# A change to a kernel

A Trainium2 kernel in raw Bass. Each change is traced through the code before it is run; then its result is given, and at the end why.

## The inputs

From the reference program:

~~~python
D_MODEL = 1024
BATCH = 1
SEQ = 256
DEPTH = 2
SB_HEAD_DIM = 64
SB_HEADS = D_MODEL // 128
SB_WIDTH = SB_HEADS * SB_HEAD_DIM
SB_BLOCK = 128
SSM_GROUP = 16
SSM_WIDTH = D_MODEL // 4
SSM_GROUPS = SSM_WIDTH // SSM_GROUP
SSM_STATE = 64
SSM_DT_MIN = 1e-3
SSM_DT_MAX = 1e-1
SSM_MAX_RE = -1e-4
CONV_WIDTH = D_MODEL // 4
CONV_K = 3
N_BRANCH = 3
IN_SIZES = (SB_WIDTH, SB_WIDTH, SB_WIDTH, SSM_WIDTH, CONV_WIDTH, CONV_WIDTH, CONV_WIDTH, N_BRANCH * D_MODEL)
IN_COLS = sum(IN_SIZES)
IN_SPLITS = [sum(IN_SIZES[:i + 1]) for i in range(len(IN_SIZES) - 1)]
FF_DIM = 7 * D_MODEL // 2
N_EXPERTS = 8
TOP_K = 2
N_DENSE = (DEPTH + 1) // 2
N_MOE = DEPTH // 2
EPS = 1e-6
kernel_name = 'hybrid_sb_s5_shortconv_moe_trunk'
~~~

The reference program's inputs, by name, type and shape:

~~~text
x: float32 [1, 256, 1024]
norm_mix: float32 [2, 1024]
w_in: float32 [2, 1024, 5632]
ssm_lambda_re: float32 [2, 16, 64]
ssm_lambda_im: float32 [2, 16, 64]
ssm_log_dt: float32 [2, 16]
ssm_b_re: float32 [2, 16, 64, 16]
ssm_b_im: float32 [2, 16, 64, 16]
ssm_c_re: float32 [2, 16, 16, 64]
ssm_c_im: float32 [2, 16, 16, 64]
ssm_d: float32 [2, 256]
ssm_w_glu: float32 [2, 256, 256]
conv_w: float32 [2, 3, 256]
w_br_a: float32 [2, 512, 1024]
w_br_b: float32 [2, 256, 1024]
w_br_c: float32 [2, 256, 1024]
w_out: float32 [2, 1024, 1024]
norm_ffn: float32 [2, 1024]
dense_w_gate: float32 [1, 1024, 3584]
dense_w_up: float32 [1, 1024, 3584]
dense_w_down: float32 [1, 3584, 1024]
moe_w_router: float32 [1, 1024, 8]
moe_w_gate: float32 [1, 8, 1024, 3584]
moe_w_up: float32 [1, 8, 1024, 3584]
moe_w_down: float32 [1, 8, 3584, 1024]
final_norm: float32 [1024]
~~~

## The kernel

This version passes the check below. Parts that the changes do not touch are left out, as marked.

~~~python
import math
import concourse.bass as bass
from concourse import mybir
from contextlib import ExitStack
def trunk_kernel(nc, x, gain_mix, w_in, lam_re, lam_im, log_dt, b_re, b_im, c_re, c_im, ssm_d, w_glu,
                 conv_w, w_br_a, w_br_b, w_br_c, w_out, gain_ffn, dense_gate, dense_up, dense_down,
                 w_router, moe_gate, moe_up, moe_down, gain_final, out):
    F32 = mybir.dt.float32
    F32R = mybir.dt.float32r
    I32 = mybir.dt.int32
    BF16 = mybir.dt.bfloat16
    ALU = mybir.AluOpType
    ACT = mybir.ActivationFunctionType
    AX = mybir.AxisListType
    P = 128
    L = x.shape[0]
    D = x.shape[1]
    DEPTH = w_in.shape[0]
    KT = D // P
# ... lines 20 to 23 left out
    QW = w_br_a.shape[1]
    HEADS = QW // DH
    HB = 4
# ... lines 27 to 33 left out
    FT = UC // P
# ... lines 35 to 62 left out
    UNROLLED = NE - 1
# ... lines 64 to 96 left out
        kind = BLOCKS[n - 2][0]
# ... lines 98 to 123 left out
    def unit_of(kind, t):
        if kind in ("q", "k", "v", "u", "h", "b", "c"):
            return f"{kind}{t}"
        if kind in ("gA", "gB", "gC", "wo") and t % 2 == 0:
            return f"{kind}{t // 2}"
        return None
    STEPS = [("q", 0), ("q", 1), ("k", 0), ("k", 1), ("v", 0), ("v", 1), ("z", 0), ("bbT", 0),
             ("u", 0), ("softplus", 0), ("h", 0), ("b", 0), ("c", 0), ("tail", 0)]
    BU_AFTER = [0, 1, 3, 4, 6, 7, 9, 10]
    YS_AFTER = [3, 4, 6, 7, 9, 10, 12, 13]
    for t in range(2 * KT):
# ... lines 135 to 139 left out
        if t == 3:
            STEPS.append(("softplus", 1))
# ... lines 142 to 149 left out
        if t == 14:
            STEPS.append(("gelu", 0))
    STEPS.append(("glu", 0))
    STEPS += [("gB", t) for t in range(KT)]
    STEPS += [("wo", t) for t in range(KT)]
    GROUPS = [("in", t) for t in range(KT * TT // 4)]
    NOT_WORK = ("z", "softplus", "tail", "attend", "ys", "gelu")
    for l in range(DEPTH):
# ... lines 158 to 160 left out
        if l == 0:
            GROUPS += [("dense", t) for t in range(NHC * FT)]
# ... lines 163 to 167 left out
    class Group:
        def __init__(self, key):
            self.n = INDEX[key]
            self.bank = self.n % WB
            self.done = self.n + 1
    routed = nc.dram_tensor("routed", [CAND * SLOTS, D], F32).ap()
    ctx = ExitStack()
    with ctx:
        def sb(name, shape, dt=F32):
            return ctx.enter_context(nc.sbuf_tensor(name, shape, dt))
        def sem(name):
            return ctx.enter_context(nc.semaphore(name))
# ... lines 180 to 186 left out
        hT = sb("hT", [P, KT, L])
# ... lines 188 to 193 left out
        rstd = sb("rstd", [P, L])
        gains = sb("gains", [P, 2 * DEPTH, KT])
        lam = sb("lam", [P, 2, DEPTH * SJ])
        logdt = sb("logdt", [P, DEPTH * SJ])
        bias = sb("bias", [P, 2])
        slot_no = sb("slot_no", [P, SLOTS])
        dskip = sb("dskip", [P, DEPTH, CT])
        convw = sb("convw", [P, DEPTH, 3, CT])
        small = sb("small", [P, 16, DEPTH * SJ])
# ... lines 203 to 209 left out
        sig = sb("sig", [P, 2, L])
# ... lines 211 to 217 left out
        qT = carve(QW // P * L).rearrange("p (t n) -> p t n", n=L)
        kT = carve(QW // P * L).rearrange("p (t n) -> p t n", n=L)
        v = carve(TT * QW).rearrange("p (t n) -> p t n", n=QW)
        AW = L + P
        attn = carve(HB * AW).rearrange("p (h n) -> p h n", n=AW)
# ... lines 223 to 236 left out
        xnT = merged
        x_in = arena[:, 0:TT * D].rearrange("p (t n) -> p t n", n=D)
        at[0] = 0
        hid = carve(2 * L).rearrange("p (b n) -> p b n", b=2)
        x_parts = [xs[:, q * KT * L:(q + 1) * KT * L].rearrange("p (k n) -> p k n", n=L) for q in range(2)]
# ... lines 242 to 277 left out
        counts = carve(NE)
        listf = carve(CAND + 3)
        total = carve(NE)
        sumsq = carve(TT)
        assert at[0] <= MERGED_AT
# ... lines 283 to 288 stand in the diff
        y_late = ring2[:, 0, :].rearrange("p (t n) -> p t n", n=D)
        acc = ctx.enter_context(nc.psum_tensor("acc", [P, 4, 512], F32))
        ssm_y = ctx.enter_context(nc.psum_tensor("ssm_y", [P, CT, L], F32))
        work = ctx.enter_context(nc.psum_tensor("work", [P, WB, 512], F32))
        attn_z = acc[:, :, 0:AW]
# ... lines 294 to 297 left out
        work_done = sem("work_done")
# ... lines 299 to 305 left out
        h_ready = sem("h_ready")
        sum_ready = sem("sum_ready")
        sq_ready = sem("sq_ready")
        rstd_ready = sem("rstd_ready")
        xn_ready = sem("xn_ready")
# ... lines 311 to 337 left out
        gelu_in = sem("gelu_in")
        gelu_out = sem("gelu_out")
        glu_ready = sem("glu_ready")
        yb_ready = sem("yb_ready")
        sig_ready = sem("sig_ready")
# ... lines 343 to 348 stand in the diff
        br_full = sem("br_full")
        down_done = sem("down_done")
        xs_hi_ready = sem("xs_hi_ready")
        xs_ready = sem("xs_ready")
        hid_hi_ready = sem("hid_hi_ready")
# ... lines 354 to 375 left out
        hg_ready = sem("hg_ready")
# ... lines 377 to 398 left out
        IN_BANKS = KT * TT // 4
        H_MIXED = [IN_BANKS, IN_BANKS + KT + 4]
        GATES = ["C", "A", "B"]
        def gate_number(l, branch, t):
            return (l * len(GATES) + GATES.index(branch)) * KT + t
        def reader(key):
            kind = key[0]
            if kind == "in":
                return h_ready, key[1] + 1
# ... lines 408 to 414 stand in the diff
                return logits_ready, 1
            if kind == "tok":
                return tok_ready, key[1] + 1
            if kind == "rank":
                return rank_read, 1
            if kind == "gather0":
                return (xe_act, xe_dve)[key[1]], 1
            l, kind, t = key
            if kind[0] == "g" and kind[1:] in GATES:
                return gate_used, gate_number(l, kind[1], t) + 1
            return {"q": (q_ready, 2 * l + t + 1), "k": (k_ready, 2 * l + t + 1), "v": (v_ready, 2 * l + t + 1),
                    "bbT": (bbT_ready, l + 1), "u": (u_ready, l + 1), "h": (h_conv_ready, l + 1),
                    "b": (b_conv_ready, l + 1), "c": (conv_u_ready, l + 1), "bu": (bu_read, l * SJ + t + 1),
                    "glu": (glu_ready, l + 1), "wo": (h_ready, H_MIXED[l] + t + 1)}[kind]
        PARAMS = 2 + 2 + 2 * DEPTH + 2
# ... lines 430 to 438 left out
        def used_up(l, name):
# ... lines 440 to 444 left out
            if name[0] == "U":
                return work_done, Group(("dense", n * FT + FT - 1)).done
            if name[:2] in ("gA", "gB", "gC", "wo"):
                return work_done, Group((l, name[:2], 2 * n + 1)).done
            return work_done, Group((l, name[0], n)).done
        class Splitter:
            def __init__(self, split):
                self.split, self.next = split, 0
            def upto(self, l, name):
                while self.next < min(SPLIT.index((l, name)) + AHEAD, S0):
                    self.split(self.next)
                    self.next += 1
# ... lines 457 to 461 left out
        def _(sp):
            for half in range(2):
                dh = slice(half * D // 2, (half + 1) * D // 2)
                sp.dma_start(x_in[:, :, dh], x[:, dh].rearrange("(t p) d -> p t d", p=P))\
                    .then_inc(x_loaded[half], 16)
            for n, (l, name) in enumerate(STREAM):
                if n == 1:
                    sp.wait_ge(params_loaded, 16 * PARAMS)
                if name in ("gC0", "gB0"):
                    if name == "gB0":
                        sp.wait_ge(work_done, Group((l, "gC", KT - 1)).done)
                    elif l:
                        sp.wait_ge(work_done, Group((l - 1, "gB", KT - 1)).done)
                    w = w_br_c[l] if name == "gC0" else w_br_b[l]
                    sp.dma_start(unit_view(br_slot[:, :], "br"), rows(w)).then_inc(br_full, 16)
                if n >= RING:
                    old_l, old = STREAM[n - RING]
                    if old[:2] == "br":
                        sp.wait_ge(work_done, Group((old_l, "g" + old[2], KT - 1)).done)
# ... lines 481 to 489 left out
            def load_unit(n, u, e, first_item=False):
# ... lines 491 to 496 left out
                else:
                    k = BLOCKS[n][3] * (KT // 2) + u // 2
                    cols_of = slice(HW * which, HW * which + HW)
# ... lines 500 to 536 left out
            sp.wait_ge(work_done, Group((DEPTH - 1, "gB", KT - 1)).done)
            sp.wait_ge(work_done, Group((DEPTH - 1, "wo", KT - 1)).done)
# ... lines 539 to 576 left out
        def _(pe):
            def begin(g):
                if g.n >= WB:
                    pe.wait_ge(*reader(GROUPS[g.n - WB]))
                return work[:, g.bank, :]
            def weights(l, name):
                s = SPLIT.index((l, name))
                pe.wait_ge(lo_ready, s + 1)
                return [unit_view(parts[:, s % PARTS, q, :], name) for q in range(2)]
# ... lines 586 to 589 left out
            def three(a, b, ia, ib):
                return [(a[x][ia], b[y][ib]) for x, y in ((0, 0), (0, 1), (1, 0))]
            def x_tile(k, tokens=slice(0, L)):
                return (slice(0, P), k, tokens)
            def await_x(event, k):
                pe.wait_ge(xs_ready, event * KT + k + 1)
            def accumulate(out_ap, pairs, start=True, stop=True, shared=False):
                for n, (a, b) in enumerate(pairs):
                    last = nc.tensor.matmul(out_ap, a, b, start=start and n == 0,
                                            stop=stop and n == len(pairs) - 1, skip_group_check=shared)
                return last
            def sum_squares(l, part):
                g = Group(("rms", l, part))
                bank = begin(g)
                if (l, part) == (DEPTH - 1, 1):
                    pe.wait_ge(sum_ready, DEPTH * (KT - 1))
                    for t in range(TT):
                        last = nc.tensor.matmul(bank[:, t:t + 1], rstd[:, t * P:t * P + P], neg_ones[:, 0:1],
                                                start=True, stop=True)
                    last.then_inc(work_done, 1)
                    return
                if part == 1:
                    pe.wait_ge(sum_ready, (l + 1) * (KT - 1))
                    nc.tensor.matmul(bank[:, 0:L], neg_ones[:, :], rstd[:, :], start=True, stop=True)\
                        .then_inc(work_done, 1)
                    return
                for k in range(KT):
                    pe.wait_ge(sq_ready, (2 * l + part) * KT + k + 1)
                    last = nc.tensor.matmul(bank[:, 0:L], neg_ones[:, :], xnT[:, k, :], start=k == 0,
                                            stop=k == KT - 1)
                last.then_inc(work_done, 1)
            pe.wait_ge(consts_made, 4)
            for t in range(KT * TT // 4):
# ... lines 623 to 625 left out
                bank = begin(g)
                for q in range(4):
                    k, tt = (4 * t + q) // TT, (4 * t + q) % TT
                    last = nc.tensor.transpose(bank[:, q * P:q * P + P], x_in[:, tt, k * P:k * P + P],
                                               ident[:, :])
                last.then_inc(work_done, 1)
# ... lines 632 to 638 stand in the diff
                    if kind in ("q", "k", "u", "h", "b", "c"):
                        w = weights(l, f"{kind}{t}")
                        for k in range(KT):
                            if kind == "q" and t == 0:
                                await_x(3 * l, k)
                            for q in range(2):
                                pairs = three(w, x_parts, x_tile(k, slice(q * P, q * P + P)), x_tile(k))
                                last = accumulate(bank[:, q * L:q * L + L], pairs, start=k == 0 and q == 0,
                                                  stop=k == KT - 1, shared=True)
                        last.then_inc(work_done, 1)
                    elif kind == "v":
                        w = weights(l, f"v{t}")
                        for tt in range(TT):
                            pairs = []
                            for k in range(KT):
                                pairs += three(x_parts, w, x_tile(k, slice(tt * P, tt * P + P)), x_tile(k))
                            last = accumulate(bank[:, tt * UC:tt * UC + UC], pairs)
                        last.then_inc(work_done, 1)
                    elif kind == "z":
# ... lines 658 to 661 left out
                        for n in range(HB):
                            h = t * HB + n
                            r = slice(DH * (h % 2), DH * (h % 2) + DH)
                            nc.tensor.matmul(acc[:, n, 0:L], kT[r, h // 2, 0:P], qT[r, h // 2, :],
                                             start=True, stop=True, skip_group_check=True)
                            last = nc.tensor.matmul(acc[:, n, L:AW], kT[r, h // 2, P:L], qT[r, h // 2, P:L],
                                                    start=False, stop=True, skip_group_check=True)
                        last.then_inc(z_done, 1)
                    elif kind == "tail":
                        pe.wait_ge(stay_masked, 2 * l + t + 1)
                        for n in range(HB):
                            nc.tensor.matmul(acc[:, n, 0:AW], neg_incl[:, :], attn[:, n, :],
                                             start=False, stop=True, skip_group_check=True)
                            last = nc.tensor.matmul(acc[:, n, P:L], neg_ones[:, :], attn[:, n, L:AW],
                                                    start=False, stop=True, skip_group_check=True)
                        last.then_inc(tail_done, 1)
                    elif kind == "attend":
# ... lines 679 to 681 left out
                        for n in range(HB):
                            h = t * HB + n
                            r = slice(DH * (h % 2), DH * (h % 2) + DH)
                            hc = slice(h * DH, h * DH + DH)
                            nc.tensor.matmul(acc[r, n // 2, 0:L], v[:, 0, hc], attn[:, n, 0:L],
                                             start=True, stop=False, skip_group_check=True)
                            last = nc.tensor.matmul(acc[r, n // 2, P:L], v[:, 1, hc], attn[:, n, L:AW],
                                                    start=False, stop=True, skip_group_check=True)
                        last.then_inc(attn_done, 1)
                    elif kind == "bbT":
# ... lines 692 to 695 left out
                        last.then_inc(work_done, 1)
                    elif kind == "bu":
# ... lines 698 to 704 left out
                        last.then_inc(work_done, 1)
                    elif kind == "ys":
# ... lines 707 to 712 left out
                    elif kind == "glu":
                        pe.wait_ge(glu_loaded, 16 * (l + 1))
                        pe.wait_ge(gelu_out, CT * (l + 1))
                        for q in range(CT):
                            last = accumulate(bank[:, q * L:q * L + L],
                                              [(wglu[:, k, q * P:q * P + P], uT[:, k, :]) for k in range(CT)])
                        last.then_inc(work_done, 1)
                    elif kind[0] == "g":
                        br = kind[1]
                        w = weights(l, f"{kind}{t // 2}")
                        tile = slice((t % 2) * P, (t % 2) * P + P)
                        pairs = []
                        for k in range(KT):
                            pairs += three(w, x_parts, x_tile(k, tile), x_tile(k))
                        accumulate(bank[:, 0:L], pairs)
# ... lines 728 to 734 left out
                        act_in = {"A": qT, "B": uT, "C": hconv}[br]
                        pairs = []
                        for n in range((QW if br == "A" else CW) // UC):
                            if br == "A":
                                w = raw_weights(l, f"brA{n}")
                            else:
                                pe.wait_ge(br_full, 16 * (2 * l + "CB".index(br) + 1))
                                w = unit_view(br_slot[:, :], "br")
# ... lines 743 to 748 stand in the diff
                            if t == 0:
                                await_x(3 * l + 1, k)
                            last = accumulate(bank[:, 0:L],
                                              three(w, x_parts, x_tile(k, slice((t % 2) * P, (t % 2) * P + P)),
                                                    x_tile(k)), start=k == 0, stop=k == KT - 1)
# ... lines 754 to 760 stand in the diff
                    for f in range(FT):
                        for n in range(KT):
                            pairs = three(w, [h_parts[:, c % 2, q, f, :] for q in range(2)],
                                          (slice(0, P), f, slice(n * P, n * P + P)), slice(0, P))
                            last = accumulate(acc[:, n // 2, (n % 2) * L:(n % 2) * L + L], pairs,
# ... lines 766 to 768 left out
                for c in range(NHC):
                    for q, name in enumerate((f"G{c}", f"U{c}")):
                        w = weights(0, name)
                        if q == 0:
                            banks = [begin(Group(("dense", c * FT + f))) for f in range(FT)]
                        order_kf = [(k, f) for k in range(KT) for f in range(FT)]
                        if c or q:
                            order_kf.sort(key=lambda kf: kf[1])
                        for k, f in order_kf:
                            if c == 0 and q == 0 and f == 0:
                                await_x(2, k)
                            last = accumulate(banks[f][:, q * L:q * L + L],
                                              three(w, x_parts, x_tile(k, slice(f * P, f * P + P)), x_tile(k)),
                                              start=k == 0, stop=k == KT - 1)
                            if q == 1 and k == KT - 1:
# ... lines 784 to 789 stand in the diff
            router = begin(Group(("router", 0)))
            pe.wait_ge(wr_loaded, 16)
            def score(k):
                pe.wait_ge(hg_ready, k + 1)
                return nc.tensor.matmul(router[0:NE, 0:L], wr[:, k, :], h_gained[:, k, :], start=k == 0,
                                        stop=k == KT - 1)
            def turn_tokens(t):
                bank = begin(Group(("tok", t)))
                for q in range(4):
                    last = nc.tensor.transpose(bank[:, q * P:q * P + P],
                                               h_gained[:, t % 2 * 4 + q, t // 2 * P:t // 2 * P + P], ident[:, :])
                last.then_inc(work_done, 1)
            def turn_residual(t):
                for q in range(4):
                    last = nc.tensor.transpose(acc[:, t, q * P:q * P + P],
                                               hT[:, t % 2 * 4 + q, t // 2 * P:t // 2 * P + P], ident[:, :])
# ... lines 806 to 808 left out
            sum_squares(DEPTH - 1, 1)
            for k in range(HALF, KT):
                last = score(k)
            last.then_inc(work_done, 1)
            turn_tokens(0)
            bank = begin(Group(("logits", 0)))
# ... lines 815 to 818 left out
            last.then_inc(work_done, 1)
            for t in range(1, 2 * TT):
                turn_tokens(t)
            bank = begin(Group(("rank", 0)))
            pe.wait_ge(chosen_ready, 1)
            for t in range(TT):
                pairs = [(ones_b[:, :], chosen[:, s, :]) for s in range(t)]
                accumulate(bank[:, t * NE:t * NE + NE], pairs + [(before_me[:, :], chosen[:, t, :])])
            accumulate(bank[:, TT * NE:TT * NE + NE], [(ones_b[:, :], chosen[:, t, :]) for t in range(TT)])\
                .then_inc(work_done, 1)
            for t in (2, 3):
                turn_residual(t)
            def gather_half(half):
                bank = begin(Group(("gather0", half)))
                for q in range(HALF):
                    d = (half * HALF + q) * P
                    last = accumulate(bank[:, q * SLOTS:q * SLOTS + SLOTS],
                                      [(xn_tok[:, t, d:d + P], pick[:, t, 0:SLOTS]) for t in range(TT)])
                last.then_inc(work_done, 1)
# ... lines 838 to 849 left out
            def block_of(kind, which, i, part):
                key = (kind, which, i if isinstance(i, int) else UNROLLED)
                return BLOCK_AT[key + (part,) if kind == "gu" else key]
            def gate_up(which, i, first_slot):
                for k in range(KT):
                    n = block_of("gu", which, i, k // (KT // 2))
                    u = k % (KT // 2) * 2
                    for kind, banks in enumerate((gate_banks, up_banks)):
# ... lines 858 to 860 left out
                        for g in range(NG):
# ... lines 862 to 865 left out
                            for q in range(4):
                                last = nc.tensor.matmul(banks[g][GRP * q:GRP * q + GRP, 0:CHUNK], x,
# ... lines 868 to 912 left out
        def _(act):
# ... lines 914 to 918 left out
            def arrived(g):
                act.wait_ge(work_done, g.done)
                return work[:, g.bank, :]
            act.dma_start(lam[:, 0, :], lam_re.rearrange("p l j -> p (l j)")).then_inc(params_loaded, 16)
            act.dma_start(lam[:, 1, :], lam_im.rearrange("p l j -> p (l j)")).then_inc(params_loaded, 16)
            for par in range(2):
                src = log_dt[par:par + 1].rearrange("q l j -> q (l j)").to_broadcast([P // 2, DEPTH * SJ])
                act.dma_start(logdt[par * (P // 2):par * (P // 2) + P // 2, :], src).then_inc(params_loaded, 16)
            for l in range(DEPTH):
                act.dma_start(gains[:, 2 * l, :], gain_mix[l]).then_inc(params_loaded, 16)
                act.dma_start(gains[:, 2 * l + 1, :], gain_ffn[l]).then_inc(params_loaded, 16)
# ... lines 930 to 932 left out
            def split(s):
# ... lines 934 to 937 left out
                nc.scalar.activation(parts[:, s % PARTS, 0, :], ring[:, n % RING, :], ACT.Copy)\
                    .then_inc(hi_ready, 1)
            splits = Splitter(split)
            def x_high(src, source, value):
                for k in range(KT):
                    act.wait_ge(source, value(k))
                    nc.scalar.activation(x_parts[0][:, k, :], src[:, k, :], ACT.Copy).then_inc(xs_hi_ready, 1)
            def square(l, part, k):
                if part == 1:
# ... lines 947 to 954 stand in the diff
                dst, n = (token_rstd, TT) if by_token else (rstd[:, :], L)
                nc.scalar.activation(dst, bank[:, 0:n], ACT.Ln, bias=bias[:, 0:1], scale=-1.0 / D)\
                    .then_inc(rms_read, 1)
                act.wait_ge(rms_read, 2 * l + part + 1)
                nc.scalar.activation(dst, dst, ACT.Exp, scale=-0.5).then_inc(rstd_ready, 1)
            act.wait_ge(consts_made, 4)
            act.preload_act_table_set("natural_log_exp_and_others")
            for k in range(KT):
                square(0, 0, k)
            splits.upto_first(1)
            root_mean_square(0, 0)
            x_high(xnT, xn_ready, lambda k: k + 1)
            splits.upto_first(AHEAD)
# ... lines 968 to 974 left out
            for l in range(DEPTH):
                if l:
                    for k in range(KT):
                        square(l, 0, k)
                    root_mean_square(l, 0)
                    x_high(xnT, xn_ready, lambda k: 2 * l * KT + k + 1)
                for kind, t in STEPS:
                    if (kind, t) == ("wo", 0):
                        act.wait_ge(work_done, Group((l, "gB", KT - 1)).done)
                        x_high(merged, merged_ready, lambda k: l * KT + k + 1)
                    if unit_of(kind, t) is not None:
                        splits.upto(l, unit_of(kind, t))
                    if kind == "q":
                        bank = arrived(Group((l, kind, t)))
                        nc.scalar.activation(qT[:, 2 * t:2 * t + 2, :].rearrange("p t n -> p (t n)"), bank[:, :],
                                             ACT.Copy, scale=SCALE).then_inc(q_ready, 1)
                    elif kind in ("h", "b"):
                        bank = arrived(Group((l, kind, t)))
                        dst = hconv if kind == "h" else bconv
                        nc.scalar.activation(dst[:, :, :].rearrange("p t n -> p (t n)"), bank[:, :], ACT.Copy)\
                            .then_inc(h_conv_ready if kind == "h" else b_conv_ready, 1)
                    elif kind == "bbT":
                        bank = arrived(Group((l, kind, t)))
                        nc.scalar.activation(bbT[:, :, :].rearrange("p t n -> p (t n)"), bank[:, :], ACT.Copy)\
                            .then_inc(bbT_ready, 1)
                    elif kind == "z":
                        act.wait_ge(z_done, 2 * l + t + 1)
                        link(nc.scalar.activation(attn[:, :, :], attn_z, ACT.Abs))
                        act.preload_act_table_set("natural_log_exp_and_others")
                        link(nc.scalar.activation(attn[:, :, :], attn[:, :, :], ACT.Exp, scale=-1.0))
                        nc.scalar.activation(attn[:, :, :], attn[:, :, :], ACT.Ln, bias=bias[:, 1:2])\
                            .then_inc(log_ready, 1)
                    elif kind == "tail":
                        act.wait_ge(tail_done, 2 * l + t + 1)
                        nc.scalar.activation(attn[:, :, :], attn_z, ACT.Exp).then_inc(w_ready, 1)
                    elif kind == "gelu":
# ... lines 1011 to 1014 left out
                    elif kind == "glu":
                        bank = arrived(Group((l, kind, t)))
                        nc.scalar.activation(bconv[:, :, :].rearrange("p t n -> p (t n)"), bank[:, :],
                                             ACT.Sigmoid).then_inc(glu_ready, 1)
                    elif kind in ("gA", "gB", "gC"):
                        n = gate_number(l, kind[1], t)
                        bank = arrived(Group((l, kind, t)))
                        if n >= 2:
                            act.wait_ge(gate_used, n - 1)
                        nc.scalar.activation(sig[:, n % 2, :], bank[:, 0:L], ACT.Sigmoid).then_inc(sig_ready, 1)
# ... lines 1025 to 1036 stand in the diff
                        .then_inc(routed_cleared, 16)
                    def hidden_high(n):
                        c, f = n // FT, n % FT
                        act.wait_ge(hid_ready, n + 1)
                        if c >= 2:
                            act.wait_ge(down_done, c - 1)
                        nc.scalar.activation(h_parts[:, c % 2, 0, f, :], hid[:, n % 2, :], ACT.Copy)\
                            .then_inc(hid_hi_ready, 1)
                    for c in range(NHC):
# ... lines 1046 to 1059 stand in the diff
                    splits.upto(0, f"D{NHC - 1}")
            act.dma_start(g_row, gain_final[0:1, :].to_broadcast([P, D])).then_inc(row_loaded, 16)
            act.wait_ge(rstd_ready, 2 * DEPTH)
            for t in range(2 * TT):
                bank = arrived(Group(("tok", t)))
                nc.scalar.activation(xn_tok[:, t // 2, (t % 2) * 512:(t % 2) * 512 + 512], bank[:, :], ACT.Copy,
# ... lines 1066 to 1070 left out
            def keep_residual(n, t):
                act.wait_ge(h_turned, n + 1)
                nc.scalar.activation(h_tok[:, t // 2, (t % 2) * 512:(t % 2) * 512 + 512], acc[:, t, :], ACT.Copy)\
# ... lines 1074 to 1076 left out
            def move_half(g):
                bank = arrived(g)
                nc.scalar.activation(xe[:, 0:HALF, 0:SLOTS],
                                     bank[:, 0:HALF * SLOTS].rearrange("p (t n) -> p t n", n=SLOTS),
                                     ACT.Copy).then_inc(xe_act, 1)
            move_half(Group(("gather0", 0)))
            def silu_gates(which, i):
                n = BLOCK_AT["gu", which, i if isinstance(i, int) else UNROLLED, 1]
                done = USED_AT[n] + uses_in("gu")
                if isinstance(i, int):
                    act.wait_ge(unit_used, done)
                else:
                    act.wait_ge(unit_used, i * USED + (done - UNROLLED * USED))
                if not isinstance(i, int) or i or which:
                    act.wait_ge(erow_ready, i * (NG * NSET) + NG * which)
                for g in range(NG):
                    nc.scalar.activation(esilu[:, g, :], gate_banks[g][:, 0:CHUNK], ACT.Silu).then_inc(silu_set, 1)
            def rows_high(i):
                n = BLOCK_AT["d", 1, i if isinstance(i, int) else UNROLLED]
                done = USED_AT[n] + uses_in("d")
                if isinstance(i, int):
                    act.wait_ge(unit_used, done)
                else:
                    act.wait_ge(unit_used, i * USED + (done - UNROLLED * USED))
# ... lines 1101 to 1103 left out
                nc.scalar.activation(y_odd[0:2 * GRP, :], acc[2 * GRP:P, 1, :], ACT.Copy).then_inc(y_moved, 1)
                nc.scalar.activation(y_out[2 * GRP:SLOTS, OUT_COLS:D], acc[SLOTS:P, 0, :], ACT.Copy)
                nc.scalar.activation(y_out[0:SLOTS, 0:OUT_COLS], acc[0:SLOTS, 0, :], ACT.Copy).then_inc(y_high, 1)
            act.preload_act_table(ACT.Silu)
# ... lines 1108 to 1123 left out
            for t in range(TT):
                act.wait_ge(h_summed, t + 1)
                last = nc.scalar.activation(xn_tok[:, t, :], h_tok[:, t, :], ACT.Square,
# ... lines 1127 to 1131 left out
        def _(dve):
# ... lines 1133 to 1137 left out
            def arrived(g):
                dve.wait_ge(work_done, g.done)
                return work[:, g.bank, :]
            tt, ts, stt = nc.vector.tensor_tensor, nc.vector.tensor_scalar, nc.vector.scalar_tensor_tensor
            for t in range(IN_BANKS):
                bank = arrived(Group(("in", t)))
                nc.vector.tensor_copy(hT[:, 2 * t:2 * t + 2, :].rearrange("p t n -> p (t n)"), bank[:, :])\
                    .then_inc(h_ready, 1)
# ... lines 1146 to 1150 left out
            splits = Splitter(split)
            def x_rest(event, src, k):
                dve.wait_ge(xs_hi_ready, event * KT + k + 1)
                tt(x_parts[1][:, k, :], src[:, k, :], x_parts[0][:, k, :].bitcast(F32), ALU.subtract)\
                    .then_inc(xs_ready, 1)
            def normalise(l, part):
                n = 2 * l + part
                dve.wait_ge(rstd_ready, n + 1)
                if n == 0:
                    dve.wait_ge(params_loaded, 16 * PARAMS)
                for k in range(KT + 1):
                    if k < KT:
                        stt(xnT[:, k, :], hT[:, k, :], gains[:, n, k:k + 1], rstd[:, :], ALU.mult, ALU.mult)\
                            .then_inc(xn_ready, 1)
                    if k and n < 2 * DEPTH - 1:
                        x_rest(3 * l + 2 * part, xnT, k - 1)
            splits.upto_first(1)
            normalise(0, 0)
            splits.upto_first(AHEAD)
            dve.wait_ge(dt_ready, 1)
            link(ts(lr, lam[:, 0, :], -1e-4, None, ALU.min))
# ... lines 1172 to 1174 left out
            link(ts(turns, angle, 1.0 / (2 * math.pi), magic, ALU.mult, ALU.add))
            link(ts(turns, turns, -magic, None, ALU.add))
# ... lines 1177 to 1180 left out
            link(ts(reduced, reduced, 3.1415925, -3.1415925, ALU.min, ALU.max))
            link(ts(upright, reduced, -1.0, None, ALU.mult))
            link(tt(upright, reduced, upright, ALU.max))
            ts(upright, upright, -1.0, math.pi / 2, ALU.mult, ALU.add).then_inc(angle_ready, 1)
# ... lines 1185 to 1191 left out
            link(ts(nr, nr, -1.0, None, ALU.add))
# ... lines 1193 to 1198 left out
            link(tt(tmp1, nr, li, ALU.mult))
            link(tt(f_im, f_im, tmp1, ALU.subtract))
            tt(f_im, f_im, den, ALU.mult).then_inc(f_ready, 1)
            def add_square(l, k):
# ... lines 1203 to 1210 stand in the diff
                old, new = slice(0, n), slice(n, 2 * n)
                bc = pc.unsqueeze(2).to_broadcast([P, SJ, n])
                bs = ps.unsqueeze(2).to_broadcast([P, SJ, n])
                tmp = rtmp[:, :, :].rearrange("p t n -> p (t n)")[:, 0:SJ * n].rearrange("p (j n) -> p j n", n=n)
# ... lines 1215 to 1233 left out
            for l in range(DEPTH):
                if l:
                    normalise(l, 0)
                for kind, t in STEPS:
                    if (kind, t) == ("wo", 0):
                        for k in range(KT):
                            x_rest(3 * l + 1, merged, k)
                    if unit_of(kind, t) is not None:
                        splits.upto(l, unit_of(kind, t))
                    if kind == "k":
                        bank = arrived(Group((l, kind, t)))
# ... lines 1245 to 1248 left out
                    elif kind == "v":
                        bank = arrived(Group((l, kind, t)))
                        nc.vector.tensor_copy(v[:, :, t * UC:t * UC + UC],
                                              bank[:, :].rearrange("p (t n) -> p t n", n=UC)).then_inc(v_ready, 1)
                    elif kind == "u":
                        bank = arrived(Group((l, kind, t)))
                        nc.vector.tensor_copy(uT[:, :, :].rearrange("p t n -> p (t n)"), bank[:, :])\
                            .then_inc(u_ready, 1)
                    elif kind == "softplus":
                        dve.wait_ge(log_ready, 2 * l + t + 1)
                        stt(attn[:, :, :], attn_z, 0.0, attn[:, :, :], ALU.max, ALU.add).then_inc(stay_ready, 1)
                    elif kind == "attend":
                        dve.wait_ge(attn_done, 2 * l + t + 1)
                        nc.vector.tensor_copy(qT[:, 2 * t:2 * t + 2, :], acc[:, 0:2, 0:L]).then_inc(attn_read, 1)
                    elif kind == "c":
                        bank = arrived(Group((l, kind, t)))
# ... lines 1265 to 1269 left out
                        for a in range(CT):
                            link(ts(hconv[:, a, :], uconv[:, a, 0:L], convw[:, l, 0, a:a + 1], None, ALU.mult))
# ... lines 1272 to 1277 left out
                    elif kind == "bu":
                        n = l * SJ + t
                        bank = arrived(Group((l, kind, t)))
# ... lines 1281 to 1292 left out
                        step = mag[:, n:n + 1].to_broadcast([P, L])
                        for s in (s_re, s_im):
                            nc.vector.tensor_tensor_scan(s, step, s, 0.0, ALU.mult, ALU.add).then_inc(scanned, 1)
                    elif kind == "gelu":
# ... lines 1297 to 1300 left out
                    elif kind == "glu":
                        dve.wait_ge(glu_ready, l + 1)
                        tt(uT[:, :, :], uT[:, :, :], bconv[:, :, :], ALU.mult).then_inc(yb_ready, 1)
                    elif kind in ("gA", "gB", "gC"):
                        n = gate_number(l, kind[1], t)
                        bank = arrived(Group((l, kind, t)))
                        dve.wait_ge(sig_ready, n + 1)
                        dst = merged[:, t, :] if kind == "gC" else prod
                        tt(dst, sig[:, n % 2, :], bank[:, L:2 * L], ALU.mult).then_inc(gate_used, 1)
# ... lines 1310 to 1312 left out
                            if kind == "gA":
                                link(last)
                            else:
                                last.then_inc(merged_ready, 1)
                                dve.wait_ge(merged_ready, l * KT + t + 1)
# ... lines 1318 to 1335 stand in the diff
                        tt(h_parts[:, c % 2, 1, f, :], hid[:, n % 2, :], h_parts[:, c % 2, 0, f, :].bitcast(F32),
                           ALU.subtract).then_inc(hid_split, 1)
                    for c in range(NHC):
                        splits.upto(0, f"G{c}")
                        if c:
                            hidden_rest(c * FT - 1)
                        splits.upto(0, f"U{c}")
                        for n in range(c * FT, c * FT + FT):
# ... lines 1344 to 1353 stand in the diff
                    hidden_rest(DENSE_TILES - 1)
                    splits.upto(0, f"D{NHC - 1}")
                    dve.wait_ge(down_done, NHC)
                    for b in range(4):
                        tt(hT[:, 2 * b:2 * b + 2, :].rearrange("p t n -> p (t n)"),
                           hT[:, 2 * b:2 * b + 2, :].rearrange("p t n -> p (t n)"), acc[:, b, :], ALU.add)\
                            .then_inc(h_ready, 1)
            link(ts(low_first, slot_no[:, 0:NE], -1.0, float(NE), ALU.mult, ALU.add))
            bank = arrived(Group(("router", 0)))
            nc.vector.tensor_copy(scores[0:NE, :], bank[0:NE, 0:L]).then_inc(scores_ready, 1)
            bank = arrived(Group(("logits", 0)))
# ... lines 1365 to 1371 left out
            link(tt(hits[:, :, :, :], logits.unsqueeze(1).to_broadcast(both),
                    stat[:, :, 0:2].rearrange("p t c -> p c t").unsqueeze(3).to_broadcast(both), ALU.is_equal))
            link(tt(hits[:, :, :, :], hits[:, :, :, :], low_first.unsqueeze(1).unsqueeze(1).to_broadcast(both),
                    ALU.mult))
            link(nc.vector.reduce_max(best[:, 0, :], hits[:, 0, :, :], AX.X))
            link(tt(mask1[:, :, :], hits[:, 0, :, :], best[:, 0, :].unsqueeze(2).to_broadcast([P, TT, NE]),
# ... lines 1378 to 1380 left out
            link(tt(mask2[:, :, :], hits[:, 1, :, :], best[:, 1, :].unsqueeze(2).to_broadcast([P, TT, NE]),
# ... lines 1382 to 1384 left out
            bank = arrived(Group(("rank", 0)))
# ... lines 1386 to 1390 left out
            for t in range(TT):
                last = ts(pick[:, t, :], slot_no[:, :], 1.0, order[:, t, 0:1], ALU.add, ALU.is_equal)
            last.then_inc(pick_ready, 1)
            link(ts(rank[:, :, :], order[:, :, :], -1.0, None, ALU.add))
            link(ts(block_no[:, :], slot_no[:, 0:NE], float(SLOTS), None, ALU.mult))
            for r in range(1, ROUNDS):
                link(ts(later[:, :, :], order[:, :, :], float(SLOTS * r + 1), float(SLOTS * (NE - 1)),
                        ALU.is_ge, ALU.mult))
                link(tt(rank[:, :, :], rank[:, :, :], later[:, :, :], ALU.add))
            link(tt(rank[:, :, :], rank[:, :, :], block_no.unsqueeze(1).to_broadcast([P, TT, NE]), ALU.add))
# ... lines 1401 to 1406 left out
            for r in range(1, ROUNDS):
                link(ts(active[:, (r - 1) * NE:r * NE], total, float(SLOTS * r), None, ALU.is_gt))
            link(nc.vector.tensor_tensor_scan(place, active, active, 0.0, ALU.add, ALU.max))
            link(tt(value, active, slot_no[:, NE:CAND], ALU.mult))
            link(tt(grid[:, :, :], place.unsqueeze(1).to_broadcast([P, XC, XC]),
                    slot_no[:, 1:XC + 1].unsqueeze(2).to_broadcast([P, XC, XC]), ALU.is_equal))
            link(tt(grid[:, :, :], grid[:, :, :], value.unsqueeze(1).to_broadcast([P, XC, XC]), ALU.mult))
            link(nc.vector.reduce_sum(listf[:, NE:CAND], grid[:, :, :], AX.X))
            link(nc.vector.tensor_copy(listf[:, 0:NE], slot_no[:, 0:NE]))
            link(ts(listf[:, CAND:CAND + 1], slot_no[:, 0:1], 0.0, None, ALU.mult))
            link(ts(listf[:, CAND + 1:CAND + 2], place[:, XC - 1:XC], float(NE), None, ALU.add))
            link(ts(listf[:, CAND + 2:CAND + 3], place[:, XC - 1:XC], float(NE - 1), None, ALU.add))
            nc.vector.tensor_copy(items[:, :], listf).then_inc(items_ready, 1)
            def move_half(g):
                bank = arrived(g)
# ... lines 1422 to 1426 left out
            link(ts(stat[:, :, 4:5], stat[:, :, 3:4], 1.0, None, ALU.add))
# ... lines 1428 to 1431 left out
            link(ts(share[:, 3, :], share[:, 2, :], -1.0, 1.0, ALU.mult, ALU.add))
# ... lines 1433 to 1486 left out
        def _(pool):
# ... lines 1488 to 1492 left out
            tt, ts = nc.gpsimd.tensor_tensor, nc.gpsimd.tensor_scalar
# ... lines 1494 to 1510 left out
            def mask(ready, number, masked):
                pool.wait_ge(ready, number)
                for lo in (0, L):
                    blk = attn[:, :, lo:lo + P]
# ... lines 1515 to 1520 left out
            def ssm_parameters(l):
                if l:
                    pool.wait_ge(states_used, l * SJ)
                    pool.wait_ge(work_done, Group((l - 1, "glu", 0)).done)
# ... lines 1525 to 1661 left out
~~~

## The check

Each version is built for the chip and then run in the instruction-level simulator with its race detector on. The run must end, and the outputs must be finite and agree with the reference within bounds. A version can fail by a data race, a semaphore race, a deadlock, NaN or inf, wrong values, a read of memory that it has not written, or a refusal by the build. The simulator fills memory that was never written with NaN and refuses most reads of bytes that still belong to an earlier tile.

## Change 1, to the kernel above

~~~diff
--- before.py
+++ after.py
@@ -283,6 +283,14 @@
         out_tile = xn_tok
         h_gained = xnT
         late_squares = cosT
+        v_tiles = v[:, :, :].rearrange("p t n -> p (t n)").rearrange("p (t n) -> p t n", n=L)
+        scaled_pair = attn[:, :, :].rearrange("p h n -> p (h n)")[:, 0:4 * L].rearrange("p (b q n) -> p b q n", b=2, q=2)
+        def squares_of(l, part, k):
+            if part == 0:
+                return xnT[:, k, :]
+            if l == DEPTH - 1:
+                return late_squares[:, k, :]
+            return qT[:, k, :] if k < KT // 2 else v_tiles[:, k - KT // 2, :]
         items = sb("items", [P, CAND + 3], I32)
         places = sb("places", [P, 2, TT], I32)
         zeros = kT.rearrange("p t n -> p (t n)")
@@ -343,6 +351,8 @@
         merged_ready = sem("merged_ready")
         silu_ready = sem("silu_ready")
         hid_ready = sem("hid_ready")
+        pair_scaled = sem("pair_scaled")
+        x_spent = sem("x_spent")
         hi_ready = sem("hi_ready")
         lo_ready = sem("lo_ready")
         half_done = sem("half_done")
@@ -408,7 +418,7 @@
             if kind == "rms":
                 return rms_read, 2 * key[1] + key[2] + 1
             if kind == "dense":
-                return hid_ready, key[1] + 1
+                return pair_scaled, key[1] + 1
             if kind == "router":
                 return scores_ready, 1
             if kind == "logits":
@@ -632,7 +642,7 @@
             for l in range(DEPTH):
                 sum_squares(l, 0)
                 for kind, t in STEPS:
-                    if kind in ("gelu", "softplus"):
+                    if kind in ("gelu", "softplus") or (l, kind, t) == (0, "wo", KT - 1):
                         continue
                     g = None if kind in NOT_WORK else Group((l, kind, t))
                     bank = None if g is None else begin(g)
@@ -743,6 +753,18 @@
                             pairs += [(w[:, k, t * P:t * P + P], act_in[:, n * (UC // P) + k, :])
                                       for k in range(UC // P)]
                         accumulate(bank[:, L:2 * L], pairs).then_inc(work_done, 1)
+                    elif (l, kind, t) == (0, "wo", KT - 2):
+                        w = weights(l, f"wo{t // 2}")
+                        banks = [bank, begin(Group((l, "wo", KT - 1)))]
+                        for k in range(KT):
+                            for n in range(2):
+                                last = accumulate(banks[n][:, 0:L],
+                                                  three(w, x_parts, x_tile(k, slice(n * P, n * P + P)), x_tile(k)),
+                                                  start=k == 0, stop=k == KT - 1)
+                                if k == KT - 1:
+                                    last.then_inc(work_done, 1)
+                            if k < KT - 1:
+                                last.then_inc(x_spent, 1)
                     elif kind == "wo":
                         w = weights(l, f"wo{t // 2}")
                         for k in range(KT):
@@ -754,7 +776,6 @@
                         last.then_inc(work_done, 1)
                 if l == 1:
                     continue
-                sum_squares(l, 1)
                 def dense_down_product(c):
                     w = weights(0, f"D{c}")
                     pe.wait_ge(hid_split, (c + 1) * FT)
@@ -784,6 +805,8 @@
                                 last.then_inc(work_done, 1)
                         if q == 0:
                             last.then_inc(half_done, 1)
+                        if c == 0 and q == 0:
+                            sum_squares(0, 1)
                     if c:
                         dense_down_product(c - 1)
                 dense_down_product(NHC - 1)
@@ -947,8 +970,14 @@
                     act.wait_ge(h_ready, H_MIXED[l] + k + 1)
                 else:
                     act.wait_ge(h_ready, H_MIXED[l] - 4 + k // 2 + 1)
-                squares = late_squares if (l, part) == (DEPTH - 1, 1) else xnT
-                nc.scalar.activation(squares[:, k, :], hT[:, k, :], ACT.Square).then_inc(sq_ready, 1)
+                nc.scalar.activation(squares_of(l, part, k), hT[:, k, :], ACT.Square).then_inc(sq_ready, 1)
+            def dense_x_high(k):
+                act.wait_ge(xn_ready, KT + k + 1)
+                if k < KT - 1:
+                    act.wait_ge(x_spent, k + 1)
+                else:
+                    act.wait_ge(work_done, Group((0, "wo", KT - 1)).done)
+                nc.scalar.activation(x_parts[0][:, k, :], xnT[:, k, :], ACT.Copy).then_inc(xs_hi_ready, 1)
             def root_mean_square(l, part):
                 bank = arrived(Group(("rms", l, part)))
                 by_token = (l, part) == (DEPTH - 1, 1)
@@ -1025,12 +1054,16 @@
                     elif kind == "wo":
                         if t == 0:
                             act.preload_act_table_set("natural_log_exp_and_others")
+                        elif l == 0 and t == KT - 1:
+                            for k in range(KT):
+                                dense_x_high(k)
+                            square(l, 1, KT - 2)
                         else:
                             square(l, 1, t - 1)
                 square(l, 1, KT - 1)
-                root_mean_square(l, 1)
-                if l == 0:
-                    x_high(xnT, xn_ready, lambda k: KT + k + 1)
+                if l:
+                    root_mean_square(l, 1)
+                else:
                     act.wait_ge(zeros_ready, 1)
                     act.dma_start(routed.rearrange("(n p) d -> p n d", p=P),
                                   zeros.unsqueeze(1).to_broadcast([P, CAND * SLOTS // P, D]))\
@@ -1046,14 +1079,17 @@
                         splits.upto(0, f"G{c}")
                         if c:
                             hidden_high(c * FT - 1)
+                        else:
+                            root_mean_square(0, 1)
                         splits.upto(0, f"U{c}")
                         for n in range(c * FT, c * FT + FT):
                             if n > c * FT:
                                 hidden_high(n - 1)
-                            bank = arrived(Group(("dense", n)))
+                            act.wait_ge(pair_scaled, n + 1)
                             if n >= 2:
                                 act.wait_ge(hid_ready, n - 1)
-                            nc.scalar.activation(sig[:, n % 2, :], bank[:, 0:L], ACT.Silu).then_inc(silu_ready, 1)
+                            nc.scalar.activation(sig[:, n % 2, :], scaled_pair[:, n % 2, 0, :], ACT.Silu)\
+                                .then_inc(silu_ready, 1)
                         if c:
                             splits.upto(0, f"D{c - 1}")
                     hidden_high(DENSE_TILES - 1)
@@ -1203,8 +1239,7 @@
                 dve.wait_ge(sq_ready, (2 * l + 1) * KT + k + 1)
                 if k >= 2:
                     dve.wait_ge(sum_ready, l * (KT - 1) + k - 1)
-                squares = late_squares if l == DEPTH - 1 else xnT
-                tt(rstd[:, :], squares[:, 0, :] if k == 1 else rstd[:, :], squares[:, k, :], ALU.add)\
+                tt(rstd[:, :], squares_of(l, 1, 0) if k == 1 else rstd[:, :], squares_of(l, 1, k), ALU.add)\
                     .then_inc(sum_ready, 1)
             def turn_table(n):
                 pc, ps, p2, p3, p4 = [power[:, q, :] for q in range(5)]
@@ -1318,18 +1353,28 @@
                     elif kind == "wo":
                         bank = arrived(Group((l, kind, t)))
                         tt(hT[:, t, :], hT[:, t, :], bank[:, 0:L], ALU.add).then_inc(h_ready, 1)
-                        if l == DEPTH - 1:
-                            dve.wait_ge(h_ready, H_MIXED[l] + t + 1)
-                            ts(h_gained[:, t, :], hT[:, t, :], gains[:, 2 * l + 1, t:t + 1], None, ALU.mult)\
-                                .then_inc(hg_ready, 1)
+                        dve.wait_ge(h_ready, H_MIXED[l] + t + 1)
+                        ts(h_gained[:, t, :], hT[:, t, :], gains[:, 2 * l + 1, t:t + 1], None, ALU.mult)\
+                            .then_inc(hg_ready if l == DEPTH - 1 else xn_ready, 1)
+                        if l == 0 and t >= KT - 2:
+                            if t == KT - 1:
+                                for k in range(KT - 2, KT):
+                                    x_rest(2, xnT, k)
+                                for k in range(KT - 2, KT):
+                                    add_square(l, k)
+                            continue
                         if t >= 2:
                             add_square(l, t - 1)
                         if t == KT - 1:
                             add_square(l, t)
+                        if (l, t) == (0, KT - 3):
+                            splits.upto(l, unit_of("wo", KT - 2))
+                            for k in range(KT - 2):
+                                x_rest(2, xnT, k)
                     if l == 0 and (kind, t) in TABLE_AFTER:
                         turn_table(TABLE_AFTER[kind, t])
                 if l == 0:
-                    normalise(l, 1)
+                    dve.wait_ge(rstd_ready, 2)
                     def hidden_rest(n):
                         c, f = n // FT, n % FT
                         dve.wait_ge(hid_hi_ready, n + 1)
@@ -1344,10 +1389,13 @@
                             if n > c * FT:
                                 hidden_rest(n - 1)
                             bank = arrived(Group(("dense", n)))
+                            tt(scaled_pair[:, n % 2, :, :], bank[:, :].rearrange("p (q n) -> p q n", n=L),
+                               rstd[:, :].unsqueeze(1).to_broadcast([P, 2, L]), ALU.mult).then_inc(pair_scaled, 1)
+                            dve.wait_ge(pair_scaled, n + 1)
                             dve.wait_ge(silu_ready, n + 1)
                             if n >= 2:
                                 dve.wait_ge(hid_split, n - 1)
-                            tt(hid[:, n % 2, :], sig[:, n % 2, :], bank[:, L:2 * L], ALU.mult)\
+                            tt(hid[:, n % 2, :], sig[:, n % 2, :], scaled_pair[:, n % 2, 1, :], ALU.mult)\
                                 .then_inc(hid_ready, 1)
                         if c:
                             splits.upto(0, f"D{c - 1}")
~~~

### Trace

1. The hunks, in order.
 - `v_tiles`, `scaled_pair` and `squares_of`: new views of `v` and `attn`. Squares for (l=0, part 1) move from `xnT` to `qT`/`v`.
 - Semaphores `pair_scaled` and `x_spent` are added.
 - The reader of a "dense" bank becomes `pair_scaled`.
 - PE skips the step ("wo", 7) of layer 0, and a new branch at ("wo", 6) fills two work banks k by k, raising `x_spent`.
 - PE's `sum_squares(0, 1)` moves from before the dense loop to after the first half (c=0, q=0).
 - ACT: `square` uses `squares_of`; `dense_x_high` is new; the wo step t=7 runs it; `root_mean_square(0, 1)` moves into c=0; Silu reads `scaled_pair`.
 - DVE: `add_square` uses `squares_of`; each wo step writes `h_gained`, layer 0 raising `xn_ready`; x_rest calls and add_square calls are regrouped, with a `continue`; `normalise(0, 1)` becomes a wait on `rstd_ready`.
 - DVE dense: a multiply by `rstd` into `scaled_pair`, then the product.

2. Views. KT = 1024 // 128 = 8, L = 256, QW = 512. `qT` has 4 tiles of 256 and `v` has 2·512 = 1024 columns, so `v_tiles` has 4. `squares_of(0, 1, k)` covers k = 0..3 and 4..7. `scaled_pair` takes 1024 of `attn`'s 4·384 = 1536 columns. ACT's square waits for `h_ready` of wo k, which follows that wo product on PE, and so gA's reads of `qT` and attend's reads of `v`. MATMULs complete in program order, as the Trainium skill states on TensorE. Those reuses are ordered.

3. Does writing `h_gained` in layer 0 destroy `merged`, since `xnT = merged`? The read side is `x_high(merged, ...)` on ACT and `x_rest(3 * l + 1, merged, k)` on DVE. The first wo bank needs `await_x(3 * l + 1, k)` for all eight k, so `xs_ready` has counted every x_rest, and each of those waited on `xs_hi_ready`. DVE's write at wo 0 waits for that bank. Closed.

4. PE at ("wo", 6). Banks: `begin(Group(wo 6))` and `begin(Group(wo 7))` wait on the readers of the groups WB earlier. PSUM has 8 banks; `acc` takes 4 and `ssm_y` (2·256 fp32) takes one, leaving at most WB = 3, so with 3 these are wo 3 and wo 4, whose `h_ready` comes without wo 6. At k=7, wo 6 then wo 7 raise `work_done`, in group order. `x_spent` rises for k=0..6, seven times. `dense_x_high(k)` waits `x_spent` k+1 for k < 7 and wo 7's `work_done` for k = 7. Each overwrite of `x_parts[0][:, k, :]` therefore follows its last read, and x_rest's write of part 1 follows `xs_hi_ready`.

5. Can ACT and DVE block each other around wo 5? DVE at t=5 runs `splits.upto(l, unit_of("wo", KT - 2))`, unit wo3, then x_rest for k = 0..5, each waiting `xs_hi_ready` ≥ 16+k+1. ACT reaches `dense_x_high` at its t=7 step, after square(0, 1, 5) at t=6, which needs only `h_ready` of wo 5, already raised. `dense_x_high(0..5)` needs `xn_ready` ≥ 8+k+1 (raised by wo 0..5) and `x_spent`, which PE supplies with wo3's weights. No cycle there.

6. ACT then runs `dense_x_high(6)` and (7), needing `xn_ready` 15 and 16. DVE raises them at wo 6 and wo 7 once the two banks arrive, before x_rest for 6 and 7. ACT's square(0, 1, 6) and (7) follow, so `sq_ready` reaches (2·0+1)·8+8 = 16. The supply side of the squares is complete.

7. Now the sums on DVE, layer 0. The code: `if l == 0 and t >= KT - 2:` with, inside, `if t == KT - 1:` and `for k in range(KT - 2, KT): add_square(l, k)`, then `continue`. Below it stand `if t >= 2: add_square(l, t - 1)` and `if t == KT - 1: add_square(l, t)`. By hand:
 - t=0, 1: none.
 - t=2: add_square(0, 1); `sum_ready` 1.
 - t=3: add_square(0, 2); 2.
 - t=4: add_square(0, 3); 3.
 - t=5: add_square(0, 4); 4. Then the early split and x_rest 0..5; no add_square there.
 - t=6: `t >= KT - 2`, not `KT - 1`; straight to `continue`. The old call here was add_square(0, 5); it is not made.
 - t=7: x_rest 6, 7; add_square(0, 6), add_square(0, 7).
Is k=5 added anywhere else? The range starts at KT - 2 = 6, and the other call sites are the two after the `continue`. None makes k=5.

8. What does the omission do? `add_square` has `if k >= 2: dve.wait_ge(sum_ready, l * (KT - 1) + k - 1)`. For l=0, k=6 the threshold is 5. Only four increments of `sum_ready` have been made, all by add_square on this same queue, and the next comes from the instruction behind the wait. DVE cannot pass. No printed line elsewhere increments `sum_ready`.

9. The rest of the machine. PE's `sum_squares(0, 1)` waits `sum_ready` ≥ (0+1)·7 = 7, while all calls together would give 6, so it would stop even without the DVE wait. ACT's `root_mean_square(0, 1)` waits on the rms bank. All three engines stand still in every schedule.

10. Remaining places, briefly. The rms group is numbered in left-out lines; PE's new order still raises rms before dense 0, whose increments come at q=1. In the dense loop, `scaled_pair[:, n % 2]` is rewritten at n+2 after DVE waited for `silu_ready` n+1, so ACT's read has finished. TABLE_AFTER is left out, so the `continue` over `turn_table` is undecided by print, but it lies behind no earlier stop.

11. Forecast. The regrouping drops the fifth partial sum of layer 0. The result is not a finite wrong total, because the counted wait inside `add_square` exceeds what its own queue can have raised. The stop at add_square(0, 6) is certain on every schedule, and the accesses traced before it are ordered. A hang is expected.

Verdict before the run: it deadlocks (chance of passing: 3 in 100).

### Result

The version deadlocked.

~~~text
DeadlockException: Deadlock detected!
simulate(): machine quiescent with 53 timeline(s) still parked — deadlock:
  core 0 I-11990: parked on SemWait { wait: SyncWait { sync_type: semaphore, id: 107, ant_name: Some("work_done"), wait_mode: sem_ge_imm, wait_value: Some(58), wait_reg: None }, receive_overhead_ns: 8 }
  core 0 I-126: parked on SemWait { wait: SyncWait { sync_type: semaphore, id: 159, ant_name: Some("lo_ready"), wait_mode: sem_ge_imm, wait_value: Some(29), wait_reg: None }, receive_overhead_ns: 0 }
  core 0 I-13263: parked on SemWait { wait: SyncWait { sync_type: semaphore, id: 117, ant_name: Some("sum_ready"), wait_mode: sem_ge_imm, wait_value: Some(5), wait_reg: None }, receive_overhead_ns: 7 }
  core 0 I-14804: parked on SemWait { wait: SyncWait { sync_type: semaphore, id: 126, ant_name: Some("stay_ready"), wait_mode: sem_ge_imm, wait_value: Some(3), wait_reg: None }, receive_overhead_ns: 35 }
[cut]
~~~

## Trying a fix

Steps 7 to 9 found it: `I-13263` waits for `sum_ready` 5, the threshold of `add_square(0, 6)`, with four raised. Parked `work_done` 58 is the rms bank behind it. The missing k = 5 must return; removing the `continue` restores it and any `turn_table` call it skips.

~~~diff
--- before.py
+++ after.py
@@ -1357,11 +1357,7 @@
                         ts(h_gained[:, t, :], hT[:, t, :], gains[:, 2 * l + 1, t:t + 1], None, ALU.mult)\
                             .then_inc(hg_ready if l == DEPTH - 1 else xn_ready, 1)
-                        if l == 0 and t >= KT - 2:
-                            if t == KT - 1:
-                                for k in range(KT - 2, KT):
-                                    x_rest(2, xnT, k)
-                                for k in range(KT - 2, KT):
-                                    add_square(l, k)
-                            continue
+                        if l == 0 and t == KT - 1:
+                            for k in range(KT - 2, KT):
+                                x_rest(2, xnT, k)
                         if t >= 2:
                             add_square(l, t - 1)
~~~

At t = 6 the ordinary call adds k = 5, after ACT's square(0, 1, 5), which precedes `dense_x_high`. At t = 7 both x_rest calls come first, then k = 6 and 7, so `sum_ready` reaches 7. No new cycle appears: those squares need only banks and `xn_ready` already raised. The dense loop, never reached before, could hide a second fault in its split order or `scaled_pair`; the printed waits look closed, so a pass is likely. Chance of passing: 88 in 100.

The patched version passed the check.

The run confirms that the fifth sum was the fault and that the reordered dense work passes; nothing was run on a chip. The patch cures it and keeps the regrouping. Whether `turn_table` was skipped rests on the left-out TABLE_AFTER, and reading 58 as the rms bank on left-out group order. "need only" is false: `dense_x_high` also waits for `x_spent`. "never reached before" holds for DVE, while PE's `sum_squares(0, 1)` and ACT's `root_mean_square(0, 1)`, at which the two engines stop, stand inside their dense loops.

## Why change 1 failed

The rule comes from the code: a counted wait can be met only if enough increments are made without passing it, and here every printed increment of `sum_ready` is made by the queue that waits on it in `add_square`, so the calls before the wait must have raised the count. Before the change `add_square(l, t - 1)` ran at every t from 2, so no index could be left out. A chip would stop too: the Trainium skill's page on debugging hangs names unsatisfiable semaphore waits as a cause of hangs.

The trace in hindsight. The forecast was right, and by the real cause. Steps 7 and 8 decided it and hold: the hand run of t = 2 to 7 found no call for k = 5, and the threshold agrees with the printed wait value. Step 9's 6 recounts correctly: k = 1, 2, 3, 4, 6, 7.

Step 4's WB = 3 is a bound from PSUM space, since the line that sets WB is left out. Step 10's doubt about `turn_table` behind the `continue` rested on the left-out TABLE_AFTER. The patched version removes that `continue`, so its pass does not settle whether a call was skipped. That step's "lies behind no earlier stop" holds for the `continue` at t = 6 only; at t = 7 it stands behind the stop of step 8.

To carry over. When a change moves, regroups or skips calls of a helper that waits on its own earlier increments, list every index the calls now make and compare the running count with each wait's threshold.
